# A change to a kernel

A Trainium2 kernel in raw Bass. Each change is traced through the code before it is run; then its result is given, and at the end why.

## The inputs

From the reference program:

~~~python
D_MODEL = 1024
BATCH = 1
SEQ = 128
DEPTH = 2
DEC_BATCH = 1
DEC_SEQ = 256
PAST_LEN = 128
GRID_W = 64
N_EVEN = (DEPTH + 1) // 2
N_ODD = DEPTH // 2
D_A = D_MODEL // 2
D_B = D_MODEL - D_A
A_HEADS = 4
A_DK = D_A // A_HEADS
A_DV = D_A // A_HEADS
B_HEADS = 8
B_DH = D_B // B_HEADS
NA_ROWS = 8
NA_COLS = 16
CHUNK = 32
Q_BLOCK = 128
CONV_W = 3
D_FF = ((8 * D_MODEL // 3 + 127) // 128) * 128
N_MOD = 9
AB_IN = 5 * D_A + 3 * D_B
EPS = 1e-6
LB_MAX = 1.0 - 1e-4
kernel_name = "hybrid_hgrn2_natten_shortconv_diffusion_step"
_drawn_inputs = setup_inputs
def setup_inputs(seed: int = 0) -> dict:
    key = jax.random.key(seed)
    ks = jax.random.split(key, 24)
    D = D_MODEL
    def nrm(k, shape, s):
        return jax.random.normal(k, shape, jnp.float32) * s
    return {
        'x_prompt': nrm(ks[0], (BATCH, SEQ, D), 1.0),
        'x_sample': nrm(ks[1], (DEC_BATCH, DEC_SEQ, D), 1.0),
        'c': nrm(ks[2], (DEC_BATCH, D), 1.0),
        'state_hgrn': nrm(ks[3], (DEC_BATCH, N_EVEN, 2, A_HEADS, A_DK, A_DV), 0.5),
        'cache_k': nrm(ks[4], (DEC_BATCH, N_EVEN, B_HEADS, PAST_LEN, B_DH), 1.0),
        'cache_v': nrm(ks[5], (DEC_BATCH, N_EVEN, B_HEADS, PAST_LEN, B_DH), 1.0),
        'c_ctx': nrm(ks[6], (D,), 1.0),
        'mod_w': nrm(ks[7], (DEPTH, D, N_MOD * D), D ** -0.5),
        'mod_b': nrm(ks[8], (DEPTH, N_MOD * D), 0.02),
        'norm_pre': 1.0 + nrm(ks[9], (DEPTH, 3, D), 0.02),
        'norm_post': 1.0 + nrm(ks[10], (DEPTH, 3, D), 0.02),
        'ffn_w_in': nrm(ks[11], (DEPTH, 2, D, 2 * D_FF), D ** -0.5),
        'ffn_w_out': nrm(ks[12], (DEPTH, 2, D_FF, D), D_FF ** -0.5),
        'ab_w_in': nrm(ks[13], (N_EVEN, D, AB_IN), D ** -0.5),
        'ab_w_out': nrm(ks[14], (N_EVEN, D_A + D_B, D), (D_A + D_B) ** -0.5),
        'a_lb': nrm(ks[15], (N_EVEN, 2, D_A), 1.0),
        'a_gnorm': 1.0 + nrm(ks[16], (N_EVEN, A_DV), 0.02),
        'b_rpb': nrm(ks[17], (N_EVEN, B_HEADS, 2 * NA_ROWS - 1, 2 * NA_COLS - 1), 0.1),
        'cv_w_in': nrm(ks[18], (N_ODD, D, 3 * D), D ** -0.5),
        'cv_conv': nrm(ks[19], (N_ODD, CONV_W, D), CONV_W ** -0.5),
        'cv_w_out': nrm(ks[20], (N_ODD, D, D), D ** -0.5),
    }
def setup_inputs(seed=0):
    import zlib
    import numpy as np
    out = dict(_drawn_inputs(seed))
    spreads = {}
    factors = {'norm_post': 2.95, 'a_gnorm': 4.979, 'b_rpb': 5.025}
    for name, (base, spread) in spreads.items():
        noise = np.random.default_rng([zlib.crc32(name.encode()), seed]).standard_normal(out[name].shape)
        drawn = base * np.exp(spread * noise) if base else spread * noise
        out[name] = __import__('jax').numpy.asarray(drawn.astype(out[name].dtype))
    for name, factor in factors.items():
        out[name] = (out[name] * factor).astype(out[name].dtype)
    return out
~~~

## The kernel

This version passes the check below. Parts that the changes do not touch are left out, as marked.

~~~python
from contextlib import ExitStack
import numpy as np
import concourse.bass as bass
from concourse import mybir
P = 128
D_MODEL, SEQ, DEC_SEQ, DEPTH = 1024, 128, 256, 2
NT = SEQ + DEC_SEQ
GROUPS = ((0, SEQ), (SEQ, NT))
KD = D_MODEL // P
D_FF = 2816
KF = D_FF // P
D_A = D_MODEL // 2
HEADS_A, HEADS_B, DH = 4, 8, 64
AB_IN = 8 * D_A
GRID_W, NA_COLS, NA_ROWS, ROWS = 64, 16, 8, DEC_SEQ // 64
RPB_W, RPB_H = 2 * NA_COLS - 1, 2 * NA_ROWS - 1
TOKS = NT // P
# ... lines 18 to 30 left out
AX = mybir.AxisListType
# ... lines 32 to 47 left out
def turned_before(g):
    names = list(MOD_GROUPS)
    return sum(1 for n in names if n not in SUMMED.values() for at in range(first_group(n), first_group(n) + MOD_GROUPS[n])
               if at < g)
def first_group(st):
    names = list(MOD_GROUPS)
    return sum(MOD_GROUPS[n] for n in names[:names.index(st)])
# ... lines 55 to 72 left out
    return np.eye(P, dtype=np.float32), masks, window[order]
# ... lines 74 to 84 left out
        elif s in SUMMED:
# ... lines 86 to 114 left out
def trunk(nc, x_prompt, x_sample, c, state_hgrn, cache_k, cache_v, c_ctx, mod_w, mod_b, norm_pre, norm_post,
# ... lines 116 to 120 left out
    with ctx:
# ... lines 122 to 125 left out
        X = sb("X", [P, KD, NT])
# ... lines 127 to 129 left out
        TT = sb("TT", [P, 4, NT])
        SQ = sb("SQ", [P, 2, NT])
        with nc.sbuf_tensor("BELOW_KPL", [P, 512], F32):
            with nc.sbuf_tensor("KPL", [P, 4, P], F32R) as KPL:
                pass
        SUMS = sb("SUMS", [P, 3 * NT])
        ACC, ROOT, RSTD = (SUMS[:, i * NT:(i + 1) * NT] for i in range(3))
        IDENT = sb("IDENT", [P, P])
        ONES = sb("ONES", [P, P])
        LMASK = sb("LMASK", [P, LEVELS, P], I32)
        WINDOW = sb("WINDOW", [P, GRID_W])
        PAR = sb("PAR", [P, NT])
        COND = sb("COND", [P, KD, 32])
        ROWS = sb("ROWS", [P, 256])
# ... lines 144 to 147 left out
        SMALL = sb("SMALL", [P, 3, 4])
        STAT = sb("STAT", [P, 8, TOKS])
        EPSC = sb("EPSC", [P, 16])[:, 0:1]
        with nc.sbuf_tensor("OUTF", [P, KD, NT], F32) as OUTF:
            with nc.sbuf_tensor("PARTS", [P, 1024], F32) as PARTS:
                pass
        HH = sb("HH", [P, KD, NT], F32R)
        HL = sb("HL", [P, KD, NT], F32R)
        MIX_WORDS = 17152
        with nc.sbuf_tensor("AH", [P, KF, NT], F32R) as AH:
            with nc.sbuf_tensor("AL", [P, KF, NT], F32R) as AL:
                pass
        with ExitStack() as over_mix:
            def under(name, *shape):
                return over_mix.enter_context(nc.sbuf_tensor(name, [P, *shape], F32R))
            BQH, BKH = under("BQH", 4, NT), under("BKH", 4, NT)
            under("BELOW_KPH", 4 * NT + 384)
            KPH = under("KPH", 4, P)
            under("BELOW_BQL", 512 + 5 * 4 * NT)
            BQL, BKL = under("BQL", 4, NT), under("BKL", 4, NT)
# ... lines 168 to 173 left out
            if len(shape) == 2:
                return v.rearrange("p (a b) -> p a b", a=shape[0])
            if len(shape) == 3:
                return v.rearrange("p (a b c) -> p a b c", a=shape[0], b=shape[1])
            return v
        W15 = 4 * NT
        AT0_BIAS = 10 * W15 + 1408
        BQ, BK, BV = mix(0, 4, NT), mix(W15, 4, NT), mix(2 * W15, TOKS, 512)
        BIAS = [mix(3 * W15, 6, GRID_W), mix(AT0_BIAS, 6, GRID_W)]
# ... lines 183 to 189 stand in the diff
        CKR = TT[:, :, :].rearrange("p a b -> p (a b)")[:, 0:512]
        QB = BK
        ATT = mix(2 * W15, UNITS, P)
        ST = mix(3 * W15 + 384, 8, P)
        OUTM = mix(AT0 + 2 * W15, KD, NT)
        KS = G.rearrange("p h n -> p (h n)").rearrange("p (u t) -> p u t", u=UNITS)
        KJ = TT[:, :, :].rearrange("p a b -> p (a b)")
        KTOK = TT[:, :, :].rearrange("p a b -> p (a b)")[:, 0:1024].rearrange("p (h j t) -> p h j t", h=2, j=4)
        KOUT = SQ[:, :, :].rearrange("p a b -> p (a b)")[:, 0:512]
# ... lines 199 to 201 left out
        OUTC = mix((2 * KD + 3) * PADDED + 1, KD, NT)
        XS = mix(0, TOKS, D_MODEL)
        XSQ = mix(TOKS * D_MODEL, TOKS, D_MODEL)
        PS = TT[:, 0:1, :].rearrange("p a (t n) -> p (a t) n", t=3)
        bank = [ctx.enter_context(nc.psum_tensor(f"bank{i}", [P, 512], F32)) for i in range(8)]
# ... lines 207 to 215 left out
        mod_turned = sem("mod_turned")
        mod_cols = sem("mod_cols")
# ... lines 218 to 252 left out
        proj_out = sem("proj_out")
        ctx_landed, ctx_turned, ctx_ready = sem("ctx_landed"), sem("ctx_turned"), sem("ctx_ready")
        bias_landed, bias_ready = [sem(f"bias_landed{i}") for i in range(2)], sem("bias_ready")
        s_mm, s_biased, s_max, s_exp = sem("s_mm"), sem("s_biased"), sem("s_max"), sem("s_exp")
        proj_lo, ctx_lo = sem("proj_lo"), sem("ctx_lo")
        p_inv, p_ready, p_turned, p_copied = sem("p_inv"), sem("p_ready"), sem("p_turned"), sem("p_copied")
        pv_done, ob_done = sem("pv_done"), sem("ob_done")
# ... lines 260 to 296 left out
        def split_act(e, st, jj, nk, i=0):
# ... lines 298 to 300 left out
            for b in range(2):
                def half(b=b):
# ... lines 303 to 305 left out
                    e.activation(WH[:, (2 * m + b) % 4, 0:nk, :], RAW[:, p, 0:nk, b * P:(b + 1) * P],
                                 ACT.Copy).then_inc(half_hi, 1)
# ... lines 308 to 336 left out
        def pe_half(e, st, jj, xh, xl, nk, out, first, last, i=0, steps=None):
# ... lines 338 to 340 left out
            for kk in steps or range(nk):
                e.matmul(out, WH[:, k, kk, :], xh(kk), start=(first and kk == 0), stop=False)
# ... lines 343 to 375 left out
        def cols3(t):
            return t[:, 0:NT]
        def rows_of(n):
            b, t = divmod(n, TOKS)
            return XS[:, t, b * 512:(b + 1) * 512]
        def sum_out(B, k):
            return B[:, 0:6 * SUM_COLS].rearrange("p (t k n) -> p t k n", t=TOKS, k=2)[:, :, k, 0]
        def partial(s, q):
            t = SUMS if q < SUMMED_IN else PARTS
            return t[:, 512 * (q % 2):512 * (q % 2) + 512].rearrange("p (c n) -> p c n", c=2)
        def sum_bank(k):
            return bank[((7, 6) if k < SUMMED_IN // 2 else (2, 3))[k % 2]]
        hh = lambda kk: HH[:, kk, :]
# ... lines 389 to 394 stand in the diff
            return bass.AP(tensor=a.tensor, offset=a.offset + at + left, ap=[a.ap[0], [2 * b, blocks], [step, 2], [1, b]])
        def two_totals(t, other, at, blocks, b, left, right, n):
            a, z = t.rearrange("p h n -> p (h n)"), other.rearrange("p h n -> p (h n)")
            step = z.offset - a.offset + right - left
            return bass.AP(tensor=a.tensor, offset=a.offset + at + left, ap=[a.ap[0], [2 * b, blocks], [step, 2], [0, n]])
        def mirrored(t):
            rows = t[:, SEQ:NT].rearrange("p (r c) -> p r c", c=GRID_W)
            return rows[:, :, ::-1]
        def in_rows(t):
            return t[:, SEQ:NT].rearrange("p (r c) -> p r c", c=GRID_W)
        block = ctx.enter_context(nc.Block())
        @block.sync
        def _(sp):
# ... lines 408 to 410 left out
            def wait_ring(g):
                if g >= RING:
# ... lines 413 to 415 left out
                    elif kind == "sum":
# ... lines 417 to 422 left out
            for n in range(2 * TOKS):
                b, t = divmod(n, TOKS)
# ... lines 425 to 430 left out
        def _(pool):
# ... lines 432 to 449 left out
            half_low("in1")
            pool.wait_ge(masks_landed, 16 * 2)
            pool.wait_ge(h_ready, 16)
            pool.dma_start(CKR, cache_k[0, 0].rearrange("h t d -> t h d")).then_inc(ctx_landed, 16)
            pool.dma_start(CV, cache_v[0, 0].rearrange("h t d -> t h d")).then_inc(ctx_landed, 16)
            def bias_load(h):
                for j in range(2):
                    off = h * RPB_H * RPB_W + (5 - j) * RPB_W + NA_COLS - 1 - (GRID_W - 1)
                    pool.dma_start(STRIP[h % 2][64 * j:64 * j + 64], bass.AP(
                        tensor=b_rpb.tensor, offset=b_rpb.offset + off,
                        ap=[[1, GRID_W], [1, STRIP_W]])).then_inc(bias_landed[h % 2], 16)
            pool.wait_ge(kout_turned, 1)
            bias_load(0)
            bias_load(1)
# ... lines 464 to 470 stand in the diff
                                   .broadcast_to([P, 6, GRID_W]), ALU.add).then_inc(bias_ready, 1)
                if h < HEADS_B - 2:
                    pool.wait_ge(bias_ready, h + 1)
                    bias_load(h + 2)
            pool.wait_ge(pv_done, 24)
            pool.dma_start(ST, state_hgrn[0, 0].rearrange("w h k v -> k (w h) v")).then_inc(state_landed, 16)
            for s in range(2, 6):
                half_low(f"in{s}")
        @block.scalar
        def _(act):
            act.dma_start(IDENT[:], identity).then_inc(setup_landed, 16)
# ... lines 482 to 490 left out
            for r0, src in rows:
                done, n = 0, src.shape[0]
                while done < n:
                    tile, at = divmod(r0 + done, P)
# ... lines 495 to 507 left out
            act.activation(LBT[:, 0, :], LBT[:, 1, :], ACT.Exp).then_inc(lb_step, 1)
            def mod_rows_out(g):
                B = bank[MOD_BANK[g]]
                act.wait_ge(mod_used, 4 * turned_before(g) + 4)
                act.wait_ge(mod_turned, turned_before(g))
                act.activation(ROWS[:], B[:, 0:256], ACT.Copy).then_inc(mod_rows, 1)
            def mod_cols_out(g):
                B = bank[MOD_BANK[g]]
                act.wait_ge(mod_turned, turned_before(g) + 1)
                act.activation(MOD[:, 8 * g:8 * g + 8, :].rearrange("p t g -> p (t g)"), B[:, 0:16],
                               ACT.Copy).then_inc(mod_cols, 1)
            def summed_rows_out(s, k):
# ... lines 520 to 522 left out
                act.activation(ROWS[:, 0:P], sum_bank(k)[:, 0:P], ACT.Copy).then_inc(sum_rows, 1)
            def summed_cols_out(s, k):
                at, n0 = 8 * first_group(SUMMED[s]) + 4 * k, summed_before(s) // 2 + k
                act.wait_ge(sum_turned, n0 + 1)
                act.activation(MOD[:, at:at + 4, :].rearrange("p (j h) g -> p j h g", j=2),
                               sum_bank(k)[:, 256:264].rearrange("p (h g j) -> p j h g", h=2, g=2),
                               ACT.Copy).then_inc(sum_cols, 1)
                if k % 2:
                    act.wait_ge(sum_cols, n0 + 1)
                    act.sem_inc(mod_cols, 1)
# ... lines 533 to 536 left out
            def open_rows_out(n):
# ... lines 538 to 540 left out
                act.activation(ROWS[:, n % 2 * P:n % 2 * P + P], bank[OPEN_BANK[n]][:, 0:P], ACT.Copy).then_inc(open_rows, 1)
            def open_cols_out(n):
                act.wait_ge(open_turned, n + 1)
                act.activation(MOD[:, 0:16, :].rearrange("p (c t) g -> p c t g", c=2)[:, :, 2 * n:2 * n + 2, :],
                               bank[OPEN_BANK[n]][:, 0:8].rearrange("p (c t g) -> p c t g", c=2, t=2),
                               ACT.Copy).then_inc(open_cols, 1)
# ... lines 547 to 568 left out
            def tile_squares(s, st, n, b, d):
# ... lines 570 to 576 left out
                act.activation(o2, cols3(B), ACT.Square).then_inc(out_sq, 1)
# ... lines 578 to 594 left out
            def x_rows_out(n):
                act.wait_ge(x_rows, n + 1)
                act.activation(rows_of(n), bank[1 + n % 3][:], ACT.Copy).then_inc(x_copied, 1)
# ... lines 598 to 618 left out
            def ffn(s):
                f, st = SUBLAYERS[s][1], f"in{s}"
                def pair(i, j):
# ... lines 622 to 624 left out
                    for b in range(2):
# ... lines 626 to 628 left out
                        act.activation(TT[:, b, :], cols3(bank[b]), ACT.Silu).then_inc(silu_done, 1)
                    nxt[1][0]()
                    nxt[1][1]()
                    for b in range(2):
                        act.wait_ge(gated, i * 6 + (2 + base + b + 1))
                        act.activation(AH[:, bass.ds(i * 6 + (j + b), 1), :], TT[:, 2 + b:3 + b, :],
                                       ACT.Copy).then_inc(act_hi, 1)
# ... lines 636 to 653 left out
            def even(s):
                def proj(tau):
                    part, q = divmod(AB_ORDER[tau // 2] * 2 + tau % 2, 4)
# ... lines 657 to 660 left out
                    if part in (3, 7):
                        if tau % 2 == 0:
                            return
                        dst = (VT if part == 3 else BV)[:, :, (q // 2) * 256:(q // 2) * 256 + 256]
                        act.wait_ge(half_used, used(f"in{s}", tau // 2, 1))
                        act.activation(dst[:, 0:2, :], ab_bank(tau - 1)[:].rearrange("p (t n) -> p t n", t=2),
                                       ACT.Copy).then_inc(proj_out, 1)
                        act.activation(dst[:, 2, :], ab_bank(tau)[:, 0:256], ACT.Copy).then_inc(proj_out, 1)
# ... lines 669 to 672 left out
                    if part == 4:
                        act.wait_ge(half_used, used(f"in{s}", tau // 2, tau % 2))
                        act.wait_ge(diag_mm, 3)
                        act.activation(G[:, q, :], cols3(B), ACT.Silu).then_inc(proj_out, 1)
# ... lines 677 to 680 left out
                    if part == 5:
                        act.activation(BQH[:, q, 0:SEQ], B[:, 0:SEQ], ACT.Copy)
                        act.activation(in_rows(BQH[:, q, :]), mirrored(B), ACT.Copy).then_inc(proj_out, 1)
                        return
                    if part == 6:
                        act.activation(KP[:, q, :], B[:, 0:SEQ], ACT.Copy)
                        act.activation(KPH[:, q, :], B[:, 0:SEQ], ACT.Copy)
                        act.activation(BKH[:, q, 0:DEC_SEQ], B[:, SEQ:NT], ACT.Copy).then_inc(proj_out, 1)
                        return
                    act.activation({0: QF, 1: FF, 2: FB}[part][:, q, :], cols3(B), ACT.Copy).then_inc(proj_out, 1)
                def gate_sigmoids(w):
                    z, k = (FF, FB)[w], (KFW, KBW)[w]
                    act.wait_ge(proj_out, 16 + 4 * w)
# ... lines 694 to 696 left out
                g0 = first_group("modC")
                for tau in range(12):
# ... lines 699 to 701 left out
                    if tau == 6:
                        act.wait_ge(ctx_turned, 1)
                        act.activation(BKH[:, :, DEC_SEQ:NT], bank[6][:].rearrange("p (a b) -> p a b", a=4),
                                       ACT.Copy).then_inc(ctx_ready, 1)
                    if tau == 9:
                        act.wait_ge(kout_turned, 1)
                        act.activation(KOUT, bank[7][:], ACT.Copy).then_inc(kout_ready, 1)
                        act.wait_ge(kout_ready, 1)
                        act.dma_start(cache_k_new[0, 0].rearrange("h t d -> t h d"),
                                      KOUT.rearrange("p (h d) -> p h d", h=HEADS_B)).then_inc(k_stored, 16)
                        mod_rows_out(g0)
                mod_cols_out(g0)
                act.wait_ge(proj_out, 12)
                act.dma_start(cache_v_new[0, 0].rearrange("h t d -> t h d"),
                              BV[:, 0, :].rearrange("p (h d) -> p h d", h=HEADS_B)).then_inc(v_stored, 16)
# ... lines 717 to 734 stand in the diff
                    if 0 <= u < 24 and u % 6 == 5:
                        act.wait_ge(pv_done, u + 1)
                        act.activation(BQ[:, u // 6, 0:SEQ], bank[7][:, 0:SEQ], ACT.Copy)
                        act.activation(in_rows(BQ[:, u // 6, :]), mirrored(bank[7]), ACT.Copy).then_inc(ob_done, 1)
                    if 2 <= step <= 24 and step % 2 == 0:
                        proj(11 + step // 2)
                    if step in (8, 16):
                        gate_sigmoids(step // 8 - 1)
                def join(lv):
                    b = 1 << lv
                    for j in range(3):
                        if lv:
                            act.wait_ge(lvl_k, 3 * (lv - 1) + j + 1)
                        act.activation(KJ[:, 512 * j:512 * j + 512].rearrange("p (m w i) -> p m w i", w=2, i=b),
                                       two_halves(KFW, KBW, 512 * j, 256 // b, b), ACT.Copy).then_inc(k_joined, 1)
                act.wait_ge(prep, 18)
                for lv in range(LEVELS):
                    join(lv)
                    if lv == 0:
                        act.wait_ge(v_stored, 16)
                        for j in range(3):
                            act.wait_ge(diag_mm, j + 1)
                            act.activation(ATT[:, 4 * j:4 * j + 4, :].rearrange("p u t -> p (u t)"), bank[j][:],
                                           ACT.Copy).then_inc(diag_out, 1)
                    proj(24 + lv)
                proj(31)
                for h in range(HEADS_A):
# ... lines 762 to 764 left out
                    act.activation(KTOK[:, h % 2].rearrange("p j t -> p (j t)"), bank[5 + h % 2][:],
                                   ACT.Copy).then_inc(k_copied, 1)
                for ht in range(4):
                    act.activation(HH[:, 4 + ht, :], BQ[:, ht, :], ACT.Copy).then_inc(cat_hi, 1)
                def head_root(h):
# ... lines 770 to 772 left out
                    act.activation(ROOT[:], cols3(bank[h]), ACT.Sqrt, bias=EPSC[:, 0:1],
                                   scale=1.0 / P).then_inc(o_root, 1)
                for h in range(HEADS_A):
# ... lines 776 to 784 left out
                    act.activation(SQ[:, h % 2, :], cols3(bank[h]), ACT.Square).then_inc(o_sq, 1)
                    act.activation(FF[:, h, :], cols3(bank[h]), ACT.Copy).then_inc(o_copied, 1)
                    if h == 1:
                        head_root(0)
                for h in range(1, HEADS_A + 1):
                    if h < HEADS_A:
                        head_root(h)
                    if h >= 1:
                        act.wait_ge(o_step, 3 * h)
                        act.activation(HH[:, h - 1, :], FF[:, h - 1, :], ACT.Copy).then_inc(cat_hi, 1)
# ... lines 795 to 800 left out
            def odd(s):
                for tau in range(24):
# ... lines 803 to 806 left out
                    if tau < 16:
                        act.wait_ge(half_used, used(f"in{s}", tau // 2, tau % 2))
                        dst = (CB if tau < 8 else CG)[:, d, :]
                        for g, (t0, t1) in enumerate(GROUPS):
                            a = act.activation(dst[:, t0 + 1 + g:t1 + 1 + g], bank[tau % 4][:, t0:t1], ACT.Copy)
                        a.then_inc(proj_out, 1)
# ... lines 813 to 837 left out
            act.sem_inc(mod_cols, 2)
# ... lines 839 to 842 left out
        def _(dve):
# ... lines 844 to 861 left out
            for d in range(KD):
                dve.wait_ge(tp_done, 2 + d)
                dve.tensor_copy(X[:, d, :], cols3(bank[1 + d % 4])).then_inc(x_set, 1)
            def coefficients(g):
                m = MOD[:, 8 * g:8 * g + 8, :]
                dve.wait_ge(mod_cols, g + 1)
# ... lines 868 to 901 left out
            def scaled(s, d):
# ... lines 903 to 905 left out
                dve.tensor_tensor(TT[:, d % 2, :], X[:, d, :], cols3(bank[5]), ALU.mult).then_inc(h_scaled, 1)
# ... lines 907 to 919 left out
            def add_terms(s, d, OUT):
                if d == 0 and s == 5:
                    return
                if d == 0:
# ... lines 924 to 926 left out
                    dve.tensor_tensor(ROOT[:], X[:, 0, :], OUT[:, 0, :], ALU.mult).then_inc(xy_done, 1)
# ... lines 928 to 933 left out
                dve.tensor_tensor(ACC[:], ACC[:], SQ[:, d % 2, :], ALU.add).then_inc(sq_added, 1)
# ... lines 935 to 938 left out
                dve.tensor_tensor(RSTD[:], RSTD[:], TT[:, 2 + d % 2, :], ALU.add).then_inc(y_added, 1)
                dve.wait_ge(out_done, 4 + 8 * s + d + 1)
                dve.wait_ge(xy_added, 6 * s + d - 1)
                dve.tensor_tensor(TT[:, 0, :], X[:, d, :], OUT[:, d, :], ALU.mult).then_inc(xy_done, 1)
                dve.wait_ge(xy_done, 8 * s + d + 1)
                dve.tensor_tensor(ROOT[:], ROOT[:], TT[:, 0, :], ALU.add).then_inc(xy_added, 1)
            def scale_y(s, OUT, d):
                dve.wait_ge(row_bcast, 2 * s + 2)
                dve.wait_ge(out_done, 4 + 8 * s + d + 1)
                dve.tensor_tensor(OUT[:, d, :], OUT[:, d, :], cols3(bank[4]), ALU.mult).then_inc(y_scaled, 1)
            def add_y(OUT, d, n):
                dve.wait_ge(y_scaled, n)
                dve.tensor_tensor(X[:, d, :], X[:, d, :], OUT[:, d, :], ALU.add).then_inc(x_new, 1)
            def turnover(s, OUT, n):
# ... lines 953 to 955 left out
                if s < 5:
                    dve.wait_ge(out_sq, 8 * s + 8)
                    dve.tensor_tensor(TT[:, 1, :], X[:, 7, :], cols3(bank[7]), ALU.mult).then_inc(xy_done, 1)
# ... lines 959 to 1001 left out
            def ffn(s):
                f, st = SUBLAYERS[s][1], f"in{s}"
                def pair(i, j):
# ... lines 1005 to 1012 left out
                    for b in range(2):
# ... lines 1014 to 1018 left out
                        dve.tensor_tensor(TT[:, 2 + b, :], TT[:, b, :], cols3(bank[2 + b]),
                                          ALU.mult).then_inc(gated, 1)
                    for b in range(2):
                        dve.wait_ge(act_hi, i * 6 + (base + b + 1))
                        at = bass.ds(i * 6 + (j + b), 1)
                        dve.tensor_tensor(AL[:, at, :], TT[:, 2 + b:3 + b, :], AH[:, at, :].bitcast(F32),
                                          ALU.subtract).then_inc(act_ready, 1)
                    mods(6, 7)
                    if s in SUMMED and j == 14:
                        coefficients(first_group(SUMMED[s]))
                ffn_pairs(dve, pair, lambda: s and coefficients(between(s)))
                for n in range(11):
# ... lines 1031 to 1033 left out
                    if s in SUMMED and n in (0, 5, 10) and 4 * (n // 5 + 2) <= summed_slots(s):
                        coefficients(first_group(SUMMED[s]) + n // 5 + 1)
# ... lines 1036 to 1041 left out
            def even(s):
                def proj(tau):
# ... lines 1044 to 1046 left out
                    elif tau % 2:
                        halves_ahead[0]()
                        halves_ahead[1]()
                def proj_low(tau):
                    part, q = divmod(AB_ORDER[tau // 2] * 2 + tau % 2, 4)
                    B = bank[tau % 4]
                    dve.wait_ge(proj_out, tau + 1)
                    if part == 5:
                        dve.tensor_tensor(BQL[:, q, 0:SEQ], B[:, 0:SEQ], BQH[:, q, 0:SEQ].bitcast(F32), ALU.subtract)
                        dve.tensor_tensor(in_rows(BQL[:, q, :]), mirrored(B), in_rows(BQH[:, q, :].bitcast(F32)),
                                          ALU.subtract).then_inc(proj_lo, 1)
                    else:
                        dve.tensor_tensor(KPL[:, q, :], B[:, 0:SEQ], KPH[:, q, :].bitcast(F32), ALU.subtract)
                        dve.tensor_tensor(BKL[:, q, 0:DEC_SEQ], B[:, SEQ:NT], BKH[:, q, 0:DEC_SEQ].bitcast(F32),
# ... lines 1061 to 1075 left out
                g0 = first_group("modC")
                for tau in range(12):
                    proj(tau)
                    if AB_ORDER[tau // 2] // 2 in (5, 6):
                        proj_low(tau)
                    if tau == 3:
                        coefficients(between(s))
                    if tau == 7:
                        dve.wait_ge(ctx_ready, 1)
                        dve.tensor_tensor(BKL[:, :, DEC_SEQ:NT], bank[6][:].rearrange("p (a b) -> p a b", a=4),
                                          BKH[:, :, DEC_SEQ:NT].bitcast(F32), ALU.subtract).then_inc(ctx_lo, 1)
                for step in range(24 + 1):
                    u = step
# ... lines 1089 to 1113 stand in the diff
                    if step in (10, 18):
                        w = step // 8 - 1
                        dve.wait_ge(sig_done, 2 * w + 2)
                        gate((FF, FB)[w], w)
                    if step in (12, 20):
                        gate((KFW, KBW)[step // 8 - 1], step // 8 - 1, k=True)
                    if step in (14, 22):
                        clamp((FF, FB)[step // 8 - 1])
                    if step == 4:
                        coefficients(g0)
                assert ticks[0] == 18, ticks
                dve.wait_ge(prep, 18)
                dve.wait_ge(s_mm, 24)
# ... lines 1127 to 1129 left out
                dve.wait_ge(proj_out, 24)
# ... lines 1131 to 1136 left out
                def cat_lo(ht):
                    dve.wait_ge(cat_hi, ht + 1)
                    dve.tensor_tensor(HL[:, 4 + ht, :], BQ[:, ht, :], HH[:, 4 + ht, :].bitcast(F32),
# ... lines 1140 to 1183 left out
                for ht in range(4):
                    cat_lo(ht)
# ... lines 1186 to 1191 left out
                dve.wait_ge(proj_out, 32)
# ... lines 1193 to 1209 left out
            def odd(s):
# ... lines 1211 to 1222 left out
                for tau in range(24):
# ... lines 1224 to 1239 left out
                    dve.wait_ge(proj_out, 32 + 8 + d + 1)
# ... lines 1241 to 1256 left out
                    dve.wait_ge(proj_out, 32 + d + 1)
# ... lines 1258 to 1296 left out
        def _(pe):
# ... lines 1298 to 1304 left out
            def mod_pair(st, n, steps=range(KD)):
# ... lines 1306 to 1308 left out
                if q == 0 and steps[0] == 0:
                    for earlier in range(g - 1, -1, -1):
                        if MOD_BANK.get(earlier) == MOD_BANK[g]:
                            pe.wait_ge(mod_cols, earlier + 1)
# ... lines 1313 to 1335 left out
            def open_turn(n):
                pick = IDENT[:].rearrange("p (q r) -> p q r", r=32)[:, :, 0:2]
                pe.wait_ge(open_rows, n + 1)
                pe.matmul(bank[OPEN_BANK[n]][:, 0:8].rearrange("p (q g) -> p q g", g=2),
                          ROWS[:, n % 2 * P:n % 2 * P + P], pick, start=True, stop=True).then_inc(open_turned, 1)
            def mod_turn(g):
                pick = IDENT[:].rearrange("p (q r) -> p q r", r=32)[:, :, 0:2]
                B = bank[MOD_BANK[g]]
                pe.wait_ge(mod_rows, turned_before(g) + 1)
# ... lines 1345 to 1347 left out
                mm.then_inc(mod_turned, 1)
            def mod_reduce(s, q):
                n0, k = summed_before(s) + q, q // 2
                if q % 2 == 0:
# ... lines 1352 to 1357 left out
                    if q == 2 and s:
                        pe.wait_ge(mod_cols, between(s) + 1)
# ... lines 1360 to 1407 left out
            def last_turnover(s):
# ... lines 1409 to 1416 left out
                sums(bank[0], SQ[:, 1, :], ones, at, closes=True).then_inc(stat_done, 1)
# ... lines 1418 to 1510 left out
            def out_four(s, order, ready):
                pe.wait_ge(out_done, 8 * s + 4)
                return pe_four(pe, f"out{s}", [cols3(bank[4 + b]) for b in range(4)], order, ready, ready, 1)
            def out_small(s):
                for n in range(2, 4):
                    for b in range(2):
                        d = 2 * n + b
                        pe.wait_ge(out_done, 8 * s + d + 1)
                        pe_half(pe, f"out{s}", d, hh, hl, 8, cols3(bank[4 + d % 4]), True, True)
            def even(s):
                def proj(tau, steps=None):
                    if steps and steps[0]:
                        pe_half(pe, f"in{s}", tau, hh, hl, 8, cols3(ab_bank(tau)), True, True, steps=steps)
                        return
                    if tau in (24, 25):
                        pe.wait_ge(s_exp, tau - 1)
                    elif tau == 26:
                        pe.wait_ge(p_copied, 24)
                    elif tau == 27:
                        pe.wait_ge(ob_done, 4)
                    else:
                        pe.wait_ge(proj_out, tau - 1 if tau in range(14, 24) else tau - 3)
# ... lines 1533 to 1535 left out
                    if part not in (3, 7):
                        pe_half(pe, f"in{s}", tau, hh, hl, 8, cols3(ab_bank(tau)), True, True, steps=steps)
# ... lines 1538 to 1554 left out
                g0 = first_group("modC")
                for tau in range(4, 12):
                    proj(tau)
                    if tau == 5:
                        pe.wait_ge(ctx_landed, 32)
                        pe.wait_ge(mod_cols, between(s) + 1)
                        for ht in range(4):
                            mm = pe.transpose(bank[6][:, ht * P:(ht + 1) * P], CKR[:, ht * P:(ht + 1) * P], IDENT[:])
                        mm.then_inc(ctx_turned, 1)
                    if tau in (6, 8):
                        mod_pair("modC", tau - 6)
                    if tau == 10:
                        mod_turn(g0)
                    if tau == 8:
                        pe.wait_ge(proj_out, 8)
                        for ht in range(4):
                            mm = pe.transpose(bank[7][:, ht * P:(ht + 1) * P], KP[:, ht, :], IDENT[:])
                        mm.then_inc(kout_turned, 1)
# ... lines 1573 to 1631 stand in the diff
                        mm = pe.matmul(bank[j][:, (u % 4) * P:(u % 4 + 1) * P], KS[:, u, :], unit(QF, u),
                                       start=True, stop=True)
                    mm.then_inc(diag_mm, 1)
                proj(24)
                for lv in range(LEVELS):
                    b = 1 << lv
                    for j in range(3):
                        if lv == 0:
                            pe.wait_ge(diag_out, j + 1)
# ... lines 1641 to 1651 left out
                pe.wait_ge(proj_out, 32)
                pe.wait_ge(lvl_q, 3 * LEVELS)
                def turn_keys(h):
                    if h >= 2:
                        pe.wait_ge(k_copied, h - 1)
                    for j, (k, blk) in enumerate(((KFW, 0), (KFW, 1), (KBW, 0), (KBW, 2))):
                        mm = pe.transpose(bank[5 + h % 2][:, j * P:(j + 1) * P], k[:, h, blk * P:(blk + 1) * P], IDENT[:])
# ... lines 1659 to 1663 left out
                def states(h):
# ... lines 1665 to 1667 left out
                    for j, blk in enumerate((0, 1, 0, 2)):
# ... lines 1669 to 1671 left out
                def head_stat(h):
                    pe.wait_ge(o_copied, h + 1)
                    pe.matmul(cols3(bank[h]), ONES[:], SQ[:, h % 2, :], start=True, stop=True).then_inc(o_stat, 1)
                pe.wait_ge(mod_cols, first_group("modD"))
# ... lines 1676 to 1682 left out
                for h in range(HEADS_A):
                    pe.wait_ge(st_ready, 4 * h + 4)
                    for t in (1, 2):
                        out = bank[h][:, t * P:(t + 1) * P]
                        first = (ST[:, h, :], KFW[:, h, P:2 * P])
                        last = (ST[:, 4 + h, :], KBW[:, h, P:2 * P])
                        pe.matmul(out, first[t - 1], QF[:, h, t * P:(t + 1) * P], start=False, stop=False)
# ... lines 1690 to 1702 left out
            def odd(s):
                first_four(s)
                mod_turn(between(s))
                for tau in range(4, 24):
                    if tau >= 20:
                        pe.wait_ge(conv_step, 4 * (tau - 20) + 1)
                    elif tau >= 4:
                        pe.wait_ge(proj_out, 32 + tau - 3)
# ... lines 1711 to 1729 left out
            pe.sem_inc(mod_turned, 2)
# ... lines 1731 to 1751 left out
~~~

## The check

Each version is built for the chip and then run in the instruction-level simulator with its race detector on. The run must end, and the outputs must be finite and agree with the reference within bounds. A version can fail by a data race, a semaphore race, a deadlock, NaN or inf, wrong values, a read of memory that it has not written, or a refusal by the build. The simulator fills memory that was never written with NaN and refuses most reads of bytes that still belong to an earlier tile.

## Change 1, to the kernel above

~~~diff
--- before.py
+++ after.py
@@ -183,7 +183,8 @@
         CV = mix(3 * W15 + 896, HEADS_B, DH)
         KP = SUMS[:, 0:512].rearrange("p (a b) -> p a b", a=4)
         STRIP_W = 5 * RPB_W + GRID_W
-        STRIP = [SUMS[:, i * STRIP_W:(i + 1) * STRIP_W] for i in range(2)]
+        STRIP = [SUMS[:, 0:STRIP_W], TT[:, 3, 0:STRIP_W]]
+        SQ_ODD = SUMS[:, NT:3 * NT].rearrange("p (a b) -> p a b", a=2)
         AT0 = 3 * W15 + 1408
         QF, KFW, FF, FB, KBW, V, G = (mix(AT0 + i * W15, 4, NT) for i in range(7))
         VT = mix(AT0 + 5 * W15, TOKS, 512)
@@ -389,6 +390,14 @@
         hl = lambda kk: HL[:, kk, :]
         def ab_bank(tau):
             return bank[tau % 4 if tau < 12 else tau % 2 if tau < 24 else 4 + tau % 4]
+        def head_block(u):
+            r = u % 6
+            return 2 * (u // 6) + r % 2, r // 2
+        def score_bank(u):
+            return bank[(4, 2, 5, 3)[u % 4]]
+        def weights_of(u):
+            h, i = head_block(u)
+            return (SQ, SQ_ODD)[h % 2][:, (i + 1) % 2, :]
         def two_halves(t, other, at, blocks, b, left=0, right=None):
             a, z = t.rearrange("p h n -> p (h n)"), other.rearrange("p h n -> p (h n)")
             step = z.offset - a.offset + (b if right is None else right) - left
@@ -464,7 +473,7 @@
             for h in range(HEADS_B):
                 pool.wait_ge(bias_landed[h % 2], 32 * (h // 2 + 1))
                 if h >= 2:
-                    pool.wait_ge(s_biased, 2 * (h - 1))
+                    pool.wait_ge(s_biased, 4 * (h // 2) - 1 + h % 2)
                 a = STRIP[h % 2]
                 rows = bass.AP(tensor=a.tensor, offset=a.offset, ap=[a.ap[0], [RPB_W, 6], [1, GRID_W]])
                 pool.tensor_tensor(BIAS[h % 2], rows, WINDOW[:].rearrange("p (a b) -> p a b", a=1)
@@ -717,18 +726,20 @@
                 for step in range(24 + 3):
                     u = step - 2
                     if 0 <= u < 24:
-                        n = P if u % 3 == 0 else NT
+                        n = NT if head_block(u)[1] else P
                         act.wait_ge(p_turned, u + 1)
                         if u == 0:
                             act.wait_ge(k_stored, 16)
-                        if u >= 2:
-                            act.wait_ge(pv_done, u - 1)
-                        act.activation(SQ[:, u % 2, 0:n], bank[6][:, 0:n], ACT.Copy).then_inc(p_copied, 1)
+                        if u % 6 >= 4:
+                            act.wait_ge(pv_done, 6 * (u // 6) + 2)
+                        elif u >= 6:
+                            act.wait_ge(pv_done, 6 * (u // 6))
+                        act.activation(weights_of(u)[:, 0:n], bank[6][:, 0:n], ACT.Copy).then_inc(p_copied, 1)
                     u = step
                     if u < 24:
                         act.wait_ge(s_max, 2 * u + 2)
-                        n = P if u % 3 == 0 else NT
-                        act.activation(TT[:, u % 4, 0:n], bank[4 + u % 2][:, 0:n], ACT.Exp,
+                        n = NT if head_block(u)[1] else P
+                        act.activation(TT[:, u % 3, 0:n], score_bank(u)[:, 0:n], ACT.Exp,
                                        bias=SMALL[:, 0, u % 4:u % 4 + 1], scale=DH ** -0.5,
                                        accum_out=SMALL[:, 1, u % 4:u % 4 + 1]).then_inc(s_exp, 1)
                     u = step - 3
@@ -1089,25 +1100,25 @@
                     if u < 24:
                         top = SMALL[:, 0, u % 4:u % 4 + 1]
                         dve.wait_ge(s_mm, u + 1)
-                        h, i = divmod(u, 3)
+                        h, i = head_block(u)
                         if i:
-                            S, x0 = bank[4 + u % 2][:, 0:DEC_SEQ], (2 - 2 * (i - 1)) * GRID_W
+                            S, x0 = score_bank(u)[:, 0:DEC_SEQ], (2 - 2 * (i - 1)) * GRID_W
                             dve.wait_ge(bias_ready, h + 1)
                             dve.scalar_tensor_tensor(S, BIAS[h % 2].rearrange("p a b -> p (a b)")
                                                      [:, x0:x0 + DEC_SEQ], DH ** 0.5, S, ALU.mult,
                                                      ALU.add).then_inc(s_biased, 1)
-                            dve.wait_ge(s_biased, 2 * h + i)
-                        dve.tensor_reduce(top, bank[4 + u % 2][:, 0:P if u % 3 == 0 else NT], AX.X,
+                            dve.wait_ge(s_biased, 4 * (u // 6) + u % 6 - 1)
+                        dve.tensor_reduce(top, score_bank(u)[:, 0:NT if i else P], AX.X,
                                           ALU.max, negate=True).then_inc(s_max, 1)
                         dve.wait_ge(s_max, 2 * u + 1)
                         dve.tensor_scalar(top, top, DH ** -0.5, None, ALU.mult).then_inc(s_max, 1)
                     u = step - 1
                     if 0 <= u < 24:
-                        n = P if u % 3 == 0 else NT
+                        n = NT if head_block(u)[1] else P
                         dve.wait_ge(s_exp, u + 1)
                         dve.reciprocal(SMALL[:, 2, u % 4:u % 4 + 1], SMALL[:, 1, u % 4:u % 4 + 1]).then_inc(p_inv, 1)
                         dve.wait_ge(p_inv, u + 1)
-                        dve.tensor_scalar(TT[:, u % 4, 0:n], TT[:, u % 4, 0:n], SMALL[:, 2, u % 4:u % 4 + 1], None,
+                        dve.tensor_scalar(TT[:, u % 3, 0:n], TT[:, u % 3, 0:n], SMALL[:, 2, u % 4:u % 4 + 1], None,
                                           ALU.mult).then_inc(p_ready, 1)
                     if 2 <= step <= 24 and step % 2 == 0:
                         proj(11 + step // 2)
@@ -1573,59 +1584,67 @@
                 pe.wait_ge(proj_lo, 8)
                 pe.wait_ge(ctx_lo, 1)
                 pe.wait_ge(kout_ready, 1)
+                def scores(u):
+                    ht, i = u // 6, head_block(u)[1]
+                    n = NT if i else P
+                    def operands(b):
+                        pb = DH * b
+                        q = [t[pb:pb + DH, ht, i * P:(i + 1) * P] for t in (BQH, BQL)]
+                        return q, [t[pb:pb + DH, ht, :] for t in ((BKH, BKL) if i else (KPH, KPL))]
+                    for x, y in ((0, 0), (0, 1), (1, 0)):
+                        for b in range(2):
+                            q, k = operands(b)
+                            mm = pe.matmul(score_bank(u + b)[:, 0:n], q[x], k[y], start=(x + y == 0), stop=(x == 1))
+                            if x == 1:
+                                mm.then_inc(s_mm, 1)
+                def values(u):
+                    h, i = 2 * (u // 6), head_block(u)[1]
+                    if i == 0:
+                        for b in range(2):
+                            pe.matmul(bank[7][DH * b:DH * b + DH, 0:P], BV[:, 0, (h + b) * DH:(h + b + 1) * DH],
+                                      weights_of(u - 1 + b)[:, 0:P], start=True, stop=True).then_inc(pv_done, 1)
+                        return
+                    for t in range(3):
+                        for b in range(2):
+                            v = CV[:, h + b, :] if t == 2 else BV[:, 1 + t, (h + b) * DH:(h + b + 1) * DH]
+                            out = bank[7][DH * b:DH * b + DH, P:NT].rearrange("p (a b) -> p a b", a=2)
+                            mm = pe.matmul(out, v, (SQ, SQ_ODD)[b][:, 0:2, t * P:(t + 1) * P], start=(t == 0),
+                                           stop=(t == 2))
+                            if t == 2:
+                                mm.then_inc(pv_done, 2)
                 for step in range(24 + 3):
                     u = step
-                    if u < 24:
-                        h, i = divmod(u, 3)
-                        ht, pb = h // 2, DH * (h % 2)
-                        S = bank[4 + u % 2]
+                    if u < 24 and u % 2 == 0:
+                        if u == 0:
+                            pe.wait_ge(proj_out, 11)
+                        if u == 2:
+                            pe.wait_ge(proj_out, 12)
+                            pe.wait_ge(mod_cols, g0 + 1)
+                        if u >= 4:
+                            pe.wait_ge(s_exp, u - 2)
+                        scores(u)
+                    u = step - 3
+                    if 0 <= u < 24 and u % 6 in (1, 5):
+                        pe.wait_ge(p_copied, u + 1)
                         if u == 1:
-                            pe.wait_ge(mod_cols, g0 + 1)
-                        if u >= 2:
-                            pe.wait_ge(s_exp, u - 1)
-                        q_hi, q_lo = (t[pb:pb + DH, ht, i * P:(i + 1) * P] for t in (BQH, BQL))
-                        if i == 0:
-                            out, k_hi, k_lo = S[:, 0:P], KPH[pb:pb + DH, ht, :], KPL[pb:pb + DH, ht, :]
-                        else:
-                            out, k_hi, k_lo = cols3(S), BKH[pb:pb + DH, ht, :], BKL[pb:pb + DH, ht, :]
-                        pe.matmul(out, q_hi, k_hi, start=True, stop=False)
-                        pe.matmul(out, q_hi, k_lo, start=False, stop=False)
-                        mm = pe.matmul(out, q_lo, k_hi, start=False, stop=True)
-                        mm.then_inc(s_mm, 1)
+                            pe.wait_ge(proj_out, 12)
+                        if u % 6 == 1 and u > 1:
+                            pe.wait_ge(ob_done, u // 6)
+                        values(u)
                     u = step - 2
                     if 0 <= u < 24:
                         pe.wait_ge(p_ready, u + 1)
                         if u >= 1:
                             pe.wait_ge(p_copied, u)
-                        for t in range(1 if u % 3 == 0 else 3):
-                            mm = pe.transpose(bank[6][:, t * P:(t + 1) * P], TT[:, u % 4, t * P:(t + 1) * P], IDENT[:])
+                        for t in range(3 if head_block(u)[1] else 1):
+                            mm = pe.transpose(bank[6][:, t * P:(t + 1) * P], TT[:, u % 3, t * P:(t + 1) * P], IDENT[:])
                         mm.then_inc(p_turned, 1)
-                    u = step - 3
-                    if 0 <= u < 24 and u % 3 != 1:
-                        h, i = divmod(u, 3)
-                        pb = DH * (h % 2)
-                        pe.wait_ge(p_copied, u + 1)
-                        if u == 0:
-                            pe.wait_ge(proj_out, 12)
-                        if u % 6 == 0 and u:
-                            pe.wait_ge(ob_done, u // 6)
-                        if i == 0:
-                            pe.matmul(bank[7][pb:pb + DH, 0:P], BV[:, 0, h * DH:(h + 1) * DH], SQ[:, u % 2, 0:P],
-                                      start=True, stop=True).then_inc(pv_done, 1)
-                        else:
-                            first = (u - 1) % 2
-                            for t, v in enumerate((BV[:, 1, h * DH:(h + 1) * DH], BV[:, 2, h * DH:(h + 1) * DH],
-                                                   CV[:, h, :])):
-                                two = SQ[:, 0:2, t * P:(t + 1) * P]
-                                out = bank[7][pb:pb + DH, P:NT].rearrange("p (a b) -> p a b", a=2)
-                                mm = pe.matmul(out if first == 0 else out[:, ::-1, :], v, two, start=(t == 0),
-                                               stop=(t == 2))
-                            mm.then_inc(pv_done, 2)
                     if step < 24:
                         proj(12 + step // 2, range(4 * (step % 2), 4 * (step % 2) + 4))
                 def unit(t, u):
                     return t[:, u // TOKS, (u % TOKS) * P:(u % TOKS + 1) * P]
                 pe.wait_ge(proj_out, 24)
+                pe.wait_ge(s_exp, 24)
                 for j in range(3):
                     pe.wait_ge(ks_done, j + 1)
                     for u in range(4 * j, 4 * j + 4):
~~~

### Trace

1. Hunks.
- H1: `STRIP[1]` moves to `TT[:, 3, 0:219]`; new `SQ_ODD` = `SUMS[:, 384:1152]`, [P, 2, 384].
- H2: `head_block`, `score_bank` (banks 4, 2, 5, 3), `weights_of` (`SQ`/`SQ_ODD`).
- H3: pool's `s_biased` wait.
- H4: act copy target, `pv_done` waits, Exp into `TT[:, u % 3]`.
- H5: dve banks, `s_biased` count, `TT` slots.
- H6: pe `scores` and `values` in pairs, `values` moved ahead of the transposes; waits on `proj_out`, `mod_cols`, `s_exp`, `p_copied`, `ob_done`; the old single-unit blocks go, with their waits `mod_cols`, `s_exp u-1`, `p_copied`, `proj_out 12`, `ob_done`.

2. Unit map. For u = 0..5, (h, i) = (0,0), (1,0), (0,1), (1,1), (0,2), (1,2). Buffers: `SQ[1]`, `SQ_ODD[1]`, `SQ[0]`, `SQ_ODD[0]`, `SQ[1]`, `SQ_ODD[1]`. u=23 gives (7,2), bank 3.

3. Slot order in `values`. i=1 sits in slot 0 and i=2 in slot 1, so `[:, 0:2, ...]` lines up with `out` columns 128..256 and 256..384 without reversal. For i=0, `weights_of(u - 1 + b)` at u=1 is unit 0 then unit 1, heads h and h+1. Shapes: lhsT [128, 64], moving 256 columns (128 for i=0), SBUF fp32. The values agree.

4. Row tiles in `scores`. b=0 uses partitions 0..63, b=1 partitions 64..127, interleaved. The Trainium skill, "PSUM — Partial Sum Buffer", says different row tiles must not write one bank at once. `score_bank(u + b)` gives 4 and 2, or 5 and 3: separate banks. In `values` the two b write bank 7 partitions 0..63 and 64..127; each `start=(t == 0)` clears bits only in its own quadrants, so the interleaved groups are independent.

5. `s_mm`, `s_exp`. Increments fall at x==1 for b=0 then b=1, so count u+1 means unit u. Matmuls complete in program order (the Trainium skill, "TensorE: Matmul & The Clock Gate"). `scores(4)` overwrites banks 4, 2 of units 0, 1 and waits `s_exp >= 2`; `scores(22)` overwrites those of 18, 19 and waits 20. Exact.

6. Banks 2 and 3, previous users. `ab_bank(10)` = 2, `ab_bank(11)` = 3. Does `proj_out >= 11` release bank 2? If tau 10, 11 are part 7, the act code returns at even tau, then at tau 11 copies `ab_bank(10)` (count 11) and `ab_bank(11)` (count 12). `act.wait_ge(proj_out, 12)` before the `BV` store fits this. Bank 2 is first written at u=0 behind 11, bank 3 at u=2 behind 12. dve readers in `proj_low` are covered by `proj_lo >= 8`. `proj` 12..23 use banks 0, 1.

7. modC bank. The old `mod_cols` wait stood at u=1, first use of bank 5; bank 5 is now first used at u=2, which has the wait. `MOD_BANK` is left out.

8. Next users of banks 2..5. `diag_mm` writes `bank[j]`, j up to 2; the new `pe.wait_ge(s_exp, 24)` covers the Exps of units 21 (bank 2) and 23 (bank 3). `proj(24)` into bank 4 and `proj(25)` into bank 5 come later on pe, behind that same wait.

9. `s_biased`. Four increments per six units. u=2 waits 0+2-1 = 1, u=5 waits 4, u=8 waits 5, u=23 waits 12+4 = 16. Pool, h=2 overwrites `BIAS[0]`, last read by u=4 (count 3): 4-1+0 = 3. h=3: u=5, count 4: 4-1+1 = 4. h=7: u=17, count 12: 12-1+1 = 12. All match. No cycle: h=1 needs no `s_biased`, and u=8 needs `bias_ready >= 3`, which needs only count 3.

10. `pv_done`. Per group +1, +1, +2, +2: 1, 2, 4, 6. Copy u=4 overwrites `SQ[1]`, read by `values(1)`; waits 2. u=5 the same. u=6..9 wait 6, after `values(5)`. u=22 waits 20. Output copy waits `u + 1` = 6, 12, 18, 24; pool waits 24. Each value is hit exactly, and only pe increments.

11. Deadlock? pe step 4: `scores(4)` needs Exp 1; `values(1)` needs `p_copied >= 2` (act step 3, after `p_turned` 2 from pe step 3). act step 6 copies u=4 behind `pv_done` 2 (pe step 4). pe step 8: `scores(8)` needs `s_exp >= 6`, `values(5)` needs `p_copied >= 6` (act step 7), transposes of unit 6 follow; act step 8 needs `p_turned` 7 and `pv_done` 6, both from there. pe step 10 needs `ob_done >= 1`, act step 8. Last: step 26 `values(23)` needs act step 25. No cycle forms.

12. `TT` ring of three. Exp u overwrites the slot of u-3. In the same act step, copy u-2 first waits `p_turned >= u-1`, so transposes through u-2 are complete, and those followed `p_ready`. At u=3: `p_turned >= 2` covers unit 0. Slot 0, words 0..384, and slot 1 overlap `CKR` (0..512), read by the context transposes before `scores(0)` on pe; `s_mm` to `s_max` orders Exp 0. The ring holds.

13. `STRIP[1]` in `TT` words 1152..1371. Clear of `CKR` and of slots 0..2 (0..1152). Earlier users include the FFN's `TT[:, 2 + b]` and `add_terms`; pool's load follows `h_ready >= 16` and `kout_turned`, downstream of that sublayer's result. The dve lines between are partly left out; the printed `scaled` uses slots 0, 1 only. It is written by DMA before the read behind `bias_landed[1]`. Later `KJ` overwrites all 1536 words in `join` on act, after Exp 23, which follows dve's `bias_ready >= 8` wait (u=21); the last strip load (h=7) landed before pool's add h=7. Ordered.

14. `SQ_ODD` in `SUMS` words 384..1152. `STRIP[0]` is 0..219: disjoint. `KP` is 0..512, overlapping 384..512 with slot 0. First write of slot 0 is copy u=3, behind `p_turned >= 4`, after the `KP` transposes on pe. Same tensor `SUMS`, so no stale owner. Partial sums alias `SUMS` only in FFN sublayers per the printed `SUMMED` uses; the turnover's `ROOT`/`RSTD` use precedes `h_ready`. Copy u=1 writes slot 1 columns 0..128, read as such; u=3, 5 write all 384 before `values(5)`. Next printed writer is `head_root` on act, long after `pv_done >= 24`. Lines 1127 to 1183, dve work after the loop, are mostly left out.

15. Bank 7 and bank 6. `values(7)` waits `ob_done >= 1`. act reads bank 7 only after `pv_done` 6. `values(1)` follows `kout_ready`. Transposes keep `p_copied >= u`. `SQ` versus `KOUT`: `k_stored` at u=0 is kept. `BV` is covered by `proj_out >= 12` at u=1.

16. Neighbours. dve's unit u starts at `s_mm >= u+1` while pe may finish u+1 in another bank. dve biases unit u+1 while act reads unit u's bank: always different banks. Small slots `u % 4` are unchanged. No allocation grows.

17. Weighing. Every recomputed count matched its loop, no certain fault was found, and no possible one survived. The riskiest new access is the write of banks 2 and 3 by `scores`, closed by `pe.wait_ge(proj_out, 11)` and `pe.wait_ge(proj_out, 12)` before and `pe.wait_ge(s_exp, 24)` after; next comes `STRIP[1]` in `TT`, closed by `pool.wait_ge(kout_turned, 1)`. The version is expected to pass.

Verdict before the run: it passes the check (chance of passing: 80 in 100).

### Result

The version failed with a data race.

~~~text
RaceCondition: Single-core race (core 0)
WRITE(SUMS) without proper synchronization with prior op READ(KPL) which is PE instruction #2418, but this WRITE is only synchronized with PE instructions through #2403.
Prior Instruction I-10226 :  PE Matmult out=[dt.float32@bank5_set:[[512, 128], [1, 128]]] in=[dt.float32r@KPL_set+128:[[512, 64], [1, 128]], dt.float32r@BQH_set+384:[[1536, 64], [1, 128]]] start_tensor_calc=False stop_tensor_calc=False tile_size=(64, 128) tile_position=(0, 0) 
Current Instruction I-1264 : ACT Activation wait:S[p_turned]>=4 out=[dt.float32@SUMS_set+384:[[1152, 128], [1, 384]]] in=[dt.float32@bank6_set:[[512, 128], [1, 384]], 0, 1, 0] func=ActivationFunctionType.Copy  update:S[p_copied]++1
~~~

## Trying a fix

The read is KPL+128, `ht` 1, into bank5: `scores(6)` at PE step 6. The write is the ACT copy of unit 3 into `SQ_ODD` slot 0, released by p_turned 4 from PE step 5, so nothing orders it behind that read. The throwaway allocation `BELOW_KPL` of 512 words is released before `SUMS` is allocated, so `KPL` is words 512..1024 of `SUMS`. The hunk's `SQ_ODD = SUMS[:, NT:3 * NT]` takes 384..1152, across it, while `scores(18)` still needs `KPL`; even unit 1's copy at 768..896 destroys `ht` 2. Waiting cannot save data needed later, so the two need separate words. `SUMS` and the rest of `TT` cannot hold both in separate words. `QF` is idle until `proj(20)`; its last 512 words, 7040..7552 of the mix area, can hold `KPL`.

~~~diff
--- before.py
+++ after.py
@@ -130,7 +130,4 @@
         TT = sb("TT", [P, 4, NT])
         SQ = sb("SQ", [P, 2, NT])
-        with nc.sbuf_tensor("BELOW_KPL", [P, 512], F32):
-            with nc.sbuf_tensor("KPL", [P, 4, P], F32R) as KPL:
-                pass
         SUMS = sb("SUMS", [P, 3 * NT])
         ACC, ROOT, RSTD = (SUMS[:, i * NT:(i + 1) * NT] for i in range(3))
@@ -164,5 +161,7 @@
             under("BELOW_KPH", 4 * NT + 384)
             KPH = under("KPH", 4, P)
-            under("BELOW_BQL", 512 + 5 * 4 * NT)
+            under("BELOW_KPL", 4 * NT)
+            KPL = under("KPL", 4, P)
+            under("BELOW_BQL", 4 * 4 * NT)
             BQL, BKL = under("BQL", 4, NT), under("BKL", 4, NT)
         MIX = sb("MIX", [P, MIX_WORDS])
~~~

The new pieces total 1536 + 512 + 6144 = 8192 words, so `BQL` stays at 13696. `KPL` covers only `QF` quarters 2 and 3, first written by `proj(22)` at ACT step 22, after the PE work that follows `scores(18)`. Its DVE write comes after the first FFN has read `AH`. The remaining risk is left-out DVE work after the loop, or gate scratch, that uses `SUMS` while `SQ_ODD` is live; that is less likely than a pass. Chance of passing: 82 in 100.

The patched version passed the check.

The run confirms that giving `KPL` its own words cures the fault, with no wait added and no part of the change given up; it was not run on a chip. "the two need separate words" is too strong: `KPL[:, 0]` and `KPL[:, 1]` are last read by `scores(0)` and `scores(6)`, and their words could be reused later. That the first FFN has finished with `AH` by then, and that `QF` is not written before `proj(20)`, rested on left-out lines, since `AB_ORDER` is not printed.

## Why change 1 failed

The rule comes from the message: a write must be ordered after every earlier access to the same bytes, under any name. Before the change the words of `KPL` were safe because nothing else in `SUMS` reached them during attention: `KP` ends at 512 and the two strips ended at 438.

A chip would be harmed (not run): the copies of units 1 and 5 into slot 1 overwrite `KPL[:, 2]` and `KPL[:, 3]` before `scores(12)` and `scores(18)` read them.

The trace in hindsight. Step 14 went wrong at "Same tensor `SUMS`, so no stale owner." It listed only views cut from `SUMS` (`STRIP[0]`, `KP`, the partial sums, `ROOT`, `RSTD`) and assumed that no other tensor shares those bytes. The nest of `BELOW_KPL` and `KPL` stands directly above `SUMS` in the printed code. Step 14 had the write of slot 0 and its wait, `p_turned >= 4`, but tested them only against the `KP` transposes. Its line "Copy u=1 writes slot 1 columns 0..128" was not turned into words of `SUMS` and held against `KPL`.

No step worked out what the allocation block lays over `SUMS`; step 16 asked only whether an allocation grows. Step 17, "no possible one survived", falls with step 14, and it ranked banks 2 and 3 as the riskiest access. The semaphore counts of steps 5, 9 and 10 hold. The patched version passed with every wait of the change left as it was.

To carry over. When a change cuts a new buffer out of an existing SBUF tensor in raw Bass, read the allocation block for every tensor whose words overlap it, such as one released before it, and turn them into word ranges. Then check that each write of the new buffer comes after the accesses to the old data under every overlaid name, and that no overlaid name is written while the new buffer is in use.
